# A change to a kernel

A Trainium2 kernel in Tile. Each change is traced through the code before it is run; then its result is given, and at the end why.

## The inputs

From the reference program:

~~~python
D_MODEL = 1024
BATCH = 1
SEQ = 1024
DEPTH = 2
GRID_W = 64
CTX_LEN = 256
N_MIXERS = 3
Q_BLOCK = 128
ROPE_THETA = 10000.0
LN_EPS = 1e-5
RMS_EPS = 1e-6
D_FF = 4 * D_MODEL
MLA_HEADS = 8
MLA_Q_RANK = 512
MLA_KV_RANK = 256
MLA_NOPE = 128
MLA_ROPE = 64
MLA_V = 128
NA_HEADS = 16
NA_HEAD_DIM = D_MODEL // NA_HEADS
NA_WIN_ROWS = 8
NA_WIN_COLS = 16
GQA_HEAD_DIM = 128
GQA_Q_HEADS = D_MODEL // GQA_HEAD_DIM
GQA_KV_HEADS = GQA_Q_HEADS // 4
GQA_GROUP = GQA_Q_HEADS // GQA_KV_HEADS
kernel_name = "hybrid_mla_na_gqa_dit_trunk"
_drawn_inputs = setup_inputs
def setup_inputs(seed: int = 0) -> dict:
    key = jax.random.key(seed)
    ks = iter(jax.random.split(key, 32))
    beta = (8.0 * DEPTH) ** -0.25
    n_a = len(range(0, DEPTH, N_MIXERS))
    n_b = len(range(1, DEPTH, N_MIXERS))
    n_c = len(range(2, DEPTH, N_MIXERS))
    D = D_MODEL
    def nrm(shape, s=1.0):
        return jax.random.normal(next(ks), shape, jnp.float32) * s
    def w(shape, fan_in, g=1.0):
        return nrm(shape, g * fan_in ** -0.5)
    def gain(shape):
        return 1.0 + nrm(shape, 0.05)
    return {
        "x": nrm((BATCH, SEQ, D)),
        "c": nrm((BATCH, D)),
        "ctx": nrm((BATCH, CTX_LEN, D)),
        "c_ctx": nrm((D,)),
        "ada_w": w((DEPTH, D, 6 * D), D),
        "ada_b": nrm((DEPTH, 6 * D), 0.02),
        "ln1_g": gain((DEPTH, D)),
        "ln1_b": nrm((DEPTH, D), 0.02),
        "ln2_g": gain((DEPTH, D)),
        "ln2_b": nrm((DEPTH, D), 0.02),
        "mlp_w1": w((DEPTH, D, D_FF), D),
        "mlp_w2": w((DEPTH, D_FF, D), D_FF, beta),
        "mla_w_dq": w((n_a, D, MLA_Q_RANK), D),
        "mla_q_norm": gain((n_a, MLA_Q_RANK)),
        "mla_w_uq": w((n_a, MLA_Q_RANK, MLA_HEADS * (MLA_NOPE + MLA_ROPE)), MLA_Q_RANK),
        "mla_w_dkv": w((n_a, D, MLA_KV_RANK + MLA_ROPE), D),
        "mla_kv_norm": gain((n_a, MLA_KV_RANK)),
        "mla_w_ukv": w((n_a, MLA_KV_RANK, MLA_HEADS * (MLA_NOPE + MLA_V)), MLA_KV_RANK),
        "mla_w_o": w((n_a, MLA_HEADS * MLA_V, D), MLA_HEADS * MLA_V, beta),
        "na_w_qkv": w((n_b, D, 3 * NA_HEADS * NA_HEAD_DIM), D),
        "na_b_qkv": nrm((n_b, 3 * NA_HEADS * NA_HEAD_DIM), 0.02),
        "na_rpb": nrm((n_b, NA_HEADS, 2 * NA_WIN_ROWS - 1, 2 * NA_WIN_COLS - 1), 0.1),
        "na_w_o": w((n_b, NA_HEADS * NA_HEAD_DIM, D), NA_HEADS * NA_HEAD_DIM, beta),
        "gqa_w_qkv": w((n_c, D, (GQA_Q_HEADS + 2 * GQA_KV_HEADS) * GQA_HEAD_DIM), D),
        "gqa_q_norm": gain((n_c, GQA_HEAD_DIM)),
        "gqa_k_norm": gain((n_c, GQA_HEAD_DIM)),
        "gqa_w_o": w((n_c, GQA_Q_HEADS * GQA_HEAD_DIM, D), GQA_Q_HEADS * GQA_HEAD_DIM, beta),
    }
def setup_inputs(seed=0):
    import zlib
    import numpy as np
    out = dict(_drawn_inputs(seed))
    spreads = {}
    factors = {'mla_w_dq': 2.907,
     'mla_q_norm': 8.0,
     'mla_w_uq': 2.906,
     'mla_kv_norm': 8.0,
     'na_b_qkv': 8.0,
     'na_rpb': 22.166}
    for name, (base, spread) in spreads.items():
        noise = np.random.default_rng([zlib.crc32(name.encode()), seed]).standard_normal(out[name].shape)
        drawn = base * np.exp(spread * noise) if base else spread * noise
        out[name] = __import__('jax').numpy.asarray(drawn.astype(out[name].dtype))
    for name, factor in factors.items():
        out[name] = (out[name] * factor).astype(out[name].dtype)
    return out
~~~

## The kernel

This version passes the check below. Parts that the changes do not touch are left out, as marked.

~~~python
import math
from contextlib import ExitStack
import numpy as np
import concourse.bass as bass
import concourse.tile as tile
from concourse import mybir
from concourse.masks import make_identity
F32 = mybir.dt.float32
F32R = mybir.dt.float32r
AF = mybir.ActivationFunctionType
ALU = mybir.AluOpType
AX = mybir.AxisListType.X
PSUM = bass.MemoryType.PSUM
DRAM = bass.MemoryType.DRAM
P = 128
D = 1024
KD = 8
# ... lines 18 to 20 left out
GR = [(0, 256), (256, 512), (768, 512)]
ALPHA = math.sqrt(2.0)
# ... lines 23 to 26 left out
NFF = 32
# ... lines 28 to 33 left out
class Trunk:
# ... lines 35 to 39 left out
    def f(self, ap):
        return ap.bitcast(F32)
# ... lines 42 to 44 left out
        nc.vector.tensor_tensor(lo, ps, self.f(hi), op=ALU.subtract)
    def split_sb(self, hi, lo, src, hi_eng="act", lo_eng="pool"):
        nc = self.nc
        h = nc.scalar.copy(hi, src) if hi_eng == "act" else nc.vector.tensor_copy(hi, src)
        e = nc.gpsimd if lo_eng == "pool" else nc.vector
        return h, e.tensor_tensor(lo, src, self.f(hi), op=ALU.subtract)
    def mm3(self, out, ah, al, bh, bl, first, last, more=False):
        mm = self.nc.tensor.matmul
        mm(out, lhsT=ah, rhs=bh, start=first, stop=False, skip_group_check=more)
        mm(out, lhsT=ah, rhs=bl, start=False, stop=False, skip_group_check=more)
        return mm(out, lhsT=al, rhs=bh, start=False, stop=last, skip_group_check=more)
# ... lines 56 to 64 left out
        self.dp = es.enter_context(tc.tile_pool(name="dram", bufs=1, space=DRAM))
        self.wp = es.enter_context(tc.tile_pool(name="wring", bufs=1))
# ... lines 67 to 91 left out
    def bank(self, tag, name, shape=(P, 512)):
        return self.psp.tile(list(shape), F32, tag=tag, bufs=2 if tag == "t" else 3, name=name)
    def wload(self, src, shape, nm, hi_eng="act", lo_eng="pool"):
        raw = self.wp.tile(shape, F32, tag="raw", bufs=3, name=f"raw{nm}")
        self.nc.sync.dma_start(raw, src)
        h = self.wp.tile(shape, F32R, tag="wh", bufs=2, name=f"wh{nm}")
        lo = self.wp.tile(shape, F32R, tag="wl", bufs=2, name=f"wl{nm}")
        self.split_sb(h, lo, raw, hi_eng, lo_eng)
        return h, lo
    def mods(self, pool, l, g, early=None):
        nc, a = self.nc, self.a
        box = {}
        first = (l, g) == (0, 0)
# ... lines 105 to 107 left out
        def step(k, hv=0):
            if k == 0:
                box["ps"] = self.bank("u", f"mps{l}{g}{hv}")
            ps = box["ps"]
            if first:
                if k % 2 == 0:
                    w = box["w"] = early(k // 2, hv)
                    src = a["ada_w"][l, k * P:(k + 2) * P, 0:2048].rearrange("(k p) (j c) -> p k j c", p=P, c=512)
                    for kk in range(2):
                        nc.sync.dma_start(w[:, kk], src[:, kk, hv::2, :])
                parts = [box["w"][:, k % 2, j, :] for j in range(2)]
            else:
                w = pool.tile([P, 2048], F32, tag="adaw", bufs=2, name=f"adaw{l}{g}{k}")
                nc.sync.dma_start(w, a["ada_w"][l, k * P:(k + 1) * P, g * 2048:(g + 1) * 2048])
                parts = [w[:, j * 512:(j + 1) * 512] for j in range(4)]
            for j, x in enumerate(parts):
                nc.tensor.matmul(ps[32 * j:32 * j + 32, :], lhsT=self.sT[:, k, :], rhs=x,
                                 start=(k == 0), stop=(k == KD - 1), tile_position=(0, 32 * j))
        def fin(hv=0):
# ... lines 127 to 134 left out
            nc.vector.tensor_tensor(row, box["ps"][0:n, :], bt, op=ALU.add)
            pt = self.bank("t", f"mpt{l}{g}{hv}", (P, 4, P))
# ... lines 137 to 185 left out
        e.tensor_tensor(t1, src, c2, op=ALU.mult)
# ... lines 187 to 196 left out
    def p1(self, es):
# ... lines 198 to 200 left out
        with ExitStack() as q:
            cqp = q.enter_context(tc.tile_pool(name="cqp", bufs=1, reuse_waits="tile"))
# ... lines 203 to 211 left out
            first = self.mods(ap, 0, 0, early)
# ... lines 213 to 216 left out
            with ExitStack() as s:
                wp = s.enter_context(tc.tile_pool(name="wdq", bufs=1))
# ... lines 219 to 225 left out
                for k in range(KD):
                    w = self.wp.tile([P, 832], F32, tag="raw", bufs=3, name=f"wr{k}")
                    ld = nc.sync.dma_start(w, a["wdqkv"][k])
                    h = wp.tile([P, 832], F32R, name=f"wdh{k}")
                    lo = wp.tile([P, 832], F32R, name=f"wdl{k}")
# ... lines 231 to 242 left out
                for sg in range(5):
# ... lines 244 to 250 left out
                    hh, hl = [], []
                    for k in range(KD):
# ... lines 253 to 255 left out
                        lo = wp.tile([P, 256], F32R, tag="hl", bufs=9, name=f"hl{sg}{k}")
# ... lines 257 to 259 left out
                    for tt in range(2):
# ... lines 261 to 265 left out
                        for k in range(KD):
                            wh, wl = wq[k]
                            f0, l0 = k == 0, k == KD - 1
# ... lines 269 to 272 left out
                        st = wp.tile([P, 4], F32, tag="st", bufs=3, name=f"st{t}")
# ... lines 274 to 291 left out
                        pt = self.bank("t", f"pt{t}", (P, 4, P))
# ... lines 293 to 296 left out
                        pt = self.bank("t", f"pu{t}", (P, 4, P))
# ... lines 298 to 302 left out
    def p1b(self):
# ... lines 304 to 308 left out
        with tc.tile_pool(name="p1b", bufs=1, reuse_waits="tile") as sp:
            def pe(hg):
                h, lo = self.wload(a["wuqp"][hg], [P, 4, 256], f"p{hg}")
                for g, (o, n) in enumerate(GR):
# ... lines 313 to 329 left out
                    for hh in range(4):
                        pt = self.bank("t", f"qt{hg}{g}{hh}", (P, 4, P))
# ... lines 332 to 339 left out
            def nope(pr):
                h, lo = self.wload(a["wuqn"][pr], [P, 4, 256], f"n{pr}")
# ... lines 342 to 357 left out
    def attn0(self):
        nc, tc, a = self.nc, self.tc, self.a
        self.od = [self.dp.tile([P, H0, 256], F32, name=f"od{i}") for i in range(5)]
        with ExitStack() as es:
            ap, v0, kp, qp, sp, v1 = (es.enter_context(tc.tile_pool(name=n, bufs=1, reuse_waits="tile"))
                                      for n in ("at0a", "at0v", "at0k", "at0q", "at0", "at0w"))
            def proj(pr):
                wh, wl = self.wload(a["wukv"][pr], [P, 2, 512], f"kv{pr}")
# ... lines 366 to 400 left out
            def softmax(h, t, q, kt, gks):
# ... lines 402 to 404 left out
                st = sp.tile([P, 6], F32, tag="st", bufs=8, name=f"st{h}{t}")
                p = sp.tile([P, NTOK], F32, tag="p", bufs=5, name=f"p{h}{t}")
                for i, gk in enumerate(gks):
# ... lines 408 to 410 left out
                    ph, pl = (x[:, 2, :] for x in self.ck[gk])
# ... lines 412 to 426 left out
            def pv(h, h2, pair, ps_, nb, vs):
                po = self.bank("u", f"po{h}{pair}", (P, 256))
                hs = slice(h2 * P, (h2 + 1) * P)
                for b in range(0, nb, 2):
                    pt = self.bank("t", f"pt{h}{pair}{b}", (P, 2, 2, P))
# ... lines 432 to 435 left out
                    th = sp.tile([P, 2, 256], F32R, tag="th", bufs=6, name=f"th{h}{pair}{b}")
                    tl = sp.tile([P, 2, 256], F32R, tag="tl", bufs=6, name=f"tl{h}{pair}{b}")
# ... lines 438 to 444 left out
            nxt = proj(0)
            todo = list(nxt[2])
            pend = None
            extra = [f for g in range(3) for f in self.mods(ap, 1, g)]
            for h in range(H0):
                pr, h2 = divmod(h, 2)
                if h2 == 0:
                    for f in todo:
                        f()
                    ks, vs, _, todo = nxt
                    todo = list(todo)
                    if pr + 1 < 4:
                        nxt = proj(pr + 1)
# ... lines 458 to 461 left out
                for pair in range(5):
                    pl = [softmax(h, t, qs_[grp_of(t)[0]], ks[h2], [0] if pair == 0 else [0, 1, 2])
# ... lines 464 to 476 left out
    def bcast(self, pool, src, nm, tag=None):
# ... lines 478 to 480 left out
    def normalise(self, pool, t, z, xh, halves=None, parts=1):
        nc = self.nc
        st = pool.tile([P, 2, 6], F32, tag="bn", bufs=2, name=f"bn{t}")
# ... lines 484 to 494 left out
    def to_hT(self, pool, tag, xhs, pair, hs, nm):
# ... lines 496 to 498 left out
        for k2 in range(KD // 2):
            pt = self.bank("t", f"ht{nm}{pair}{k2}", (P, 2, 256))
            for c in range(2):
                for i in range(2):
                    k = k2 * 2 + c
                    nc.tensor.transpose(pt[:, c, i * P:(i + 1) * P], xhs[i][:, k * P:(k + 1) * P], self.ident)
            for c in range(2):
                k = k2 * 2 + c
                tmp = pool.tile([P, tag[1]], F32, tag=tag[0], bufs=3, name=f"htmp{nm}{pair}{k}")[:, 0:256]
                nc.scalar.activation(tmp, pt[:, c, :], AF.Identity, scale=hs[:, 0, k:k + 1], bias=hs[:, 1, k:k + 1])
                h, lo = hT[k]
                self.split_sb(h[:, off:off + 256], lo[:, off:off + 256], tmp, hi_eng="dve", lo_eng="pool" if k % 2 else "dve")
    def to_hF(self, xhs, pair, hs, nm):
        nc = self.nc
        g, off = grp_of(pair * 2)
        if g not in self.hf:
            self.hf[g] = self.hfp.tile([P, KD, GR[g][1]], F32, name=f"hf{nm}{g}")
        for k2 in range(KD // 2):
            pt = self.bank("t", f"ht{nm}{pair}{k2}", (P, 2, 256))
            for c in range(2):
                for i in range(2):
                    k = k2 * 2 + c
                    nc.tensor.transpose(pt[:, c, i * P:(i + 1) * P], xhs[i][:, k * P:(k + 1) * P], self.ident)
            for c in range(2):
                k = k2 * 2 + c
                nc.scalar.activation(self.hf[g][:, k, off:off + 256], pt[:, c, :], AF.Identity,
                                     scale=hs[:, 0, k:k + 1], bias=hs[:, 1, k:k + 1])
    def hT_tiles(self, g, pair, nm):
        n = GR[g][1]
        key = (nm, g)
        pool = self.hp0 if g == 0 else self.hp
        if key not in self.hT:
            self.hT[key] = [tuple(pool.tile([P, n], F32R, tag=f"hT{g}_{k}_{b}", bufs=1, name=f"hT{nm}{g}{k}{b}")
                                  for b in range(2)) for k in range(KD)]
        return self.hT[key]
    def wo(self, l, w_dram, resid, hsi, nm, pools=None):
        nc, tc, a = self.nc, self.tc, self.a
        pairs = list(range(5)) if l == 0 else list(range(1, 5))
        self.x1 = {}
        with ExitStack() as es:
            def pool(n):
                return es.enter_context(tc.tile_pool(name=f"{n}{l}", bufs=1, reuse_waits="tile"))
            wp, op = pools or (pool("wow"), pool("woo"))
            sp = pool("wo")
            w = []
            def load_w(k):
                wr = self.wp.tile([P, D], F32, tag="raw", bufs=3, name=f"wor{l}{k}")
                nc.sync.dma_start(wr, w_dram[k * P:(k + 1) * P, :])
                h = wp.tile([P, D], F32R, name=f"woh{l}{k}")
                lo = wp.tile([P, D], F32R, name=f"wol{l}{k}")
                self.split_sb(h, lo, wr, lo_eng="pool" if k % 2 else "dve")
                w.append((h, lo))
            def load_o(t):
                pair, i = divmod(t, 2)
                o = self.wp.tile([P, KD, P], F32, tag="raw", bufs=3, name=f"or{l}{t}")
                nc.sync.dma_start(o, self.od[pair][:, :, i * P:(i + 1) * P])
                oh = op.tile([P, KD, P], F32R, tag="oh", bufs=2, name=f"oh{l}{t}")
                ol = op.tile([P, KD, P], F32R, tag="ol", bufs=2, name=f"ol{l}{t}")
                self.split_sb(oh, ol, o, lo_eng="dve")
                return oh, ol
            gates, os_ = {}, {}
# ... lines 560 to 563 left out
            if l == 1:
                lg = self.bcast(sp, a["ln2_g"][0], "wolg")
                lb = self.bcast(sp, a["ln2_b"][0], "wolb")
            def load_x(t):
                x = sp.tile([P, D], F32, tag="xr", bufs=4, name=f"xr{l}{t}")
                nc.sync.dma_start(x, resid(t))
                if l == 1:
                    nc.gpsimd.tensor_tensor(x, x, lg, op=ALU.mult)
                    nc.vector.tensor_tensor(x, x, lb, op=ALU.add)
                return x
            def mm(t, o, pys, k):
                for n in range(2):
                    ns = slice(n * 512, (n + 1) * 512)
                    self.mm3(pys[n], o[0][:, k, :], o[1][:, k, :], w[k][0][:, ns], w[k][1][:, ns],
                             k == 0, k == KD - 1)
            def banks(t):
                return [self.bank("ud"[n], f"py{l}{t}{n}") for n in range(2)]
            for pair in pairs:
                v = 1 if pair == 0 else 0
                if v not in gates:
                    gates[v] = self.bcast(sp, self.grow[l][0][v], f"g1{l}{v}", "gate")
                xhs = []
                for i in range(2):
# ... lines 587 to 636 stand in the diff
            split("S2")
# ... lines 638 to 752 stand in the diff
        pairs = list(range(5)) if l == 0 else list(range(1, 5))
        with ExitStack() as es:
            def pool(n, st=es, **kw):
                return st.enter_context(tc.tile_pool(name=f"{n}{l}", bufs=1, reuse_waits="tile", **kw))
            up, yp, ep = pool("du"), pool("dy"), pool("de")
            top = ExitStack()
            rp, xp = pool("dr", top), pool("dx", top)
            y = {t: yp.tile([P, D], F32, name=f"y{l}{t}") for p in pairs for t in (2 * p, 2 * p + 1)}
            gates, aff = {}, []
            def gate(v):
                if v not in gates:
                    gates[v] = self.bcast(ep, self.grow[l][1][v], f"g2{l}{v}", f"row{v}")
                return gates[v]
            def weights(bi, fs):
                ws = []
                for i, f in enumerate(fs):
                    wr = self.wp.tile([P, D], F32, tag="raw", bufs=3, name=f"w2r{l}{f}")
# ... lines 770 to 776 stand in the diff
                    ws.append((h, lo))
                return ws
            def residual(t):
                if not aff:
                    for n in ("ln1_g", "ln1_b"):
                        x = self.bcast(rp, a[n][l], f"{n}{l}", f"row{len(aff)}")
                        nc.vector.tensor_scalar(x, x, ALPHA, None, op0=ALU.mult)
                        aff.append(x)
                x = ep.tile([P, D], F32, tag="xr", bufs=2, name=f"xa{l}{t}")
                nc.sync.dma_start(x, self.x1[t])
                nc.gpsimd.tensor_tensor(x, x, aff[0], op=ALU.mult)
                nc.gpsimd.tensor_tensor(x, x, aff[1], op=ALU.add)
                self.x1[t] = self.dp.tile([P, D], F32, name=f"x1e{l}{t}")
                nc.scalar.dma_start(self.x1[t], x)
            def prep(t, v):
                x = ep.tile([P, D], F32, tag="xr", bufs=2, name=f"xq{l}{t}")
                nc.sync.dma_start(x, self.x1[t])
                nc.gpsimd.tensor_tensor(y[t], y[t], gate(v), op=ALU.mult)
                nc.vector.tensor_tensor(y[t], y[t], x, op=ALU.add)
            fin = []
            def emit(t):
                if not fin:
                    fin.append(self.bcast(ep, a["ln2_g"][l], f"ln2g{l}", "row1"))
                    fin.append(self.bcast(ep, a["ln2_b"][l], f"ln2b{l}", "row2"))
                cut = 640 if t == 7 else 512
                parts = [(nc.vector, slice(0, cut)), (nc.vector if t == 9 else nc.gpsimd, slice(cut, D))]
                for e, sl in parts:
                    e.tensor_tensor(y[t][:, sl], y[t][:, sl], fin[0][:, sl], op=ALU.mult)
                    e.tensor_tensor(y[t][:, sl], y[t][:, sl], fin[1][:, sl], op=ALU.add)
                    if t == 9:
                        nc.scalar.dma_start(self.out[(t - 2) * P:(t - 1) * P, sl], y[t][:, sl])
                if t < 9:
                    nc.scalar.dma_start(self.out[(t - 2) * P:(t - 1) * P, :], y[t])
            def load(bi, fs, p):
                g, off = grp_of(2 * p)
                u = up.tile([P, 4, 2, 256], F32R, tag="ub", bufs=3, name=f"ub{l}{bi}{p}")
                for i, f in enumerate(fs):
                    nc.sync.dma_start(self.f(u[:, i]), self.ud[f][g][:, :, off:off + 256])
                return u
            def products(bi, t, i, u, w2, n):
                ns = slice(n * 512, (n + 1) * 512)
                sl = slice(i * P, (i + 1) * P)
                py = self.bank("ud"[n], f"py{l}{bi}{t}{n}")
                for c, (wh, wl) in enumerate(w2):
                    self.mm3(py, u[:, c, 0, sl], u[:, c, 1, sl], wh[:, ns], wl[:, ns], c == 0, c == len(w2) - 1)
                return py, ns
            order = sorted(y)
            f = 0
            blocks = []
# ... lines 826 to 831 stand in the diff
                if final:
                    top.close()
                    if hpools:
                        hpools()
# ... lines 836 to 842 stand in the diff
                            pys = [products(bi, t, i, u, w2, n) for n in range(2)]
                            def half(n, t=t, pys=pys):
                                py, ns = pys[n]
                                if l == 1:
                                    nc.vector.tensor_tensor(y[t][:, ns], py, y[t][:, ns], op=ALU.add)
                                    return
                                ty = ep.tile([P, 512], F32, tag="r", bufs=2, name=f"ty{l}{t}{n}")
                                nc.vector.tensor_tensor(ty, py, gates[v][:, ns], op=ALU.mult)
                                nc.gpsimd.tensor_tensor(y[t][:, ns], y[t][:, ns], ty, op=ALU.add)
                            self.normalise(ep, f"{l}m{t}", y[t], y[t], half, 2 if l == 1 and t == 9 else 1)
                            if l == 1:
                                emit(t)
                                continue
                            if t >= 2:
                                self.x2[t] = self.dp.tile([P, D], F32, name=f"x2d{t}")
                                nc.scalar.dma_start(self.x2[t], y[t])
                            if i == 1:
                                self.to_hT(ep, ("htmp", 256), [y[t - 1], y[t]], p, self.hs[1][v], nm2)
                            continue
                        for n in range(2):
                            py, ns = products(bi, t, i, u, w2, n)
                            if bi == 0:
                                nc.scalar.copy(y[t][:, ns], py)
                            else:
                                nc.vector.tensor_tensor(y[t][:, ns], py, y[t][:, ns], op=ALU.add)
                        if bi == len(blocks) - 2:
                            prep(t, v)
                    if nw is None and not final:
                        nw = weights(bi + 1, blocks[bi + 1])
                    if 1 <= bi < len(blocks) - 2 and order:
                        residual(order.pop(0))
                w2 = nw
    def attn1(self, nm, last):
        nc, tc, a = self.nc, self.tc, self.a
        self.od = [None] + [self.dp.tile([P, KD, 256], F32, name=f"oe{i}") for i in range(1, 5)]
        hf = (slice(0, 64), slice(64, 128))
        with ExitStack() as es:
            qp, kp, vp, sp = (es.enter_context(tc.tile_pool(name=n, bufs=1, reuse_waits="tile"))
                              for n in ("at1q", "at1k", "at1v", "at1"))
            def project(p):
                ws, qS = {}, {}
                kS = kp.tile([P, 2, NTOK], F32R, tag="kS", bufs=2, name=f"kS{p}")
                vS = vp.tile([P, 10, 2, P], F32R, tag="vS", bufs=2, name=f"vS{p}")
                def mm(s, g):
                    n = GR[g][1]
                    if s not in ws:
                        ws[s] = self.wload(a["nqkv"][s, p], [P, KD, P], f"n{p}{s}")
                    pj = self.bank("u", f"nj{p}{s}{g}")
                    hT = self.hT[(nm, g)]
                    wh, wl = ws[s]
                    for k in range(KD):
                        if k in (2, 4, 6):
                            yield
                        self.mm3(pj[:, 0:n], wh[:, k, :], wl[:, k, :], hT[k][0], hT[k][1], k == 0, k == KD - 1)
                    tmp = sp.tile([P, 512], F32, tag="jt", bufs=2, name=f"njt{p}{s}{g}")
# ... lines 898 to 904 left out
                def query(g):
                    x = yield from mm(0, g)
                    q = qp.tile([P, 2, 2, 512], F32R, tag="qS", bufs=3, name=f"qS{p}{g}")
                    for b in range(2):
                        d, e = hf[b], hf[1 - b]
                        nc.vector.tensor_copy(q[d, b, 0, :], x[d, :])
                        nc.gpsimd.tensor_tensor(q[d, b, 1, :], x[d, :], self.f(q[d, b, 0, :]), op=ALU.subtract)
                        nc.scalar.copy(q[e, b, 1, :], self.f(q[d, b, 0, :]))
                        nc.vector.tensor_copy(q[e, b, 0, :], self.f(q[d, b, 1, :]))
                    qS[g] = q
                def key(g):
                    o, n = GR[g]
                    x = yield from mm(1, g)
                    for b in range(2):
                        d, e = hf[b], hf[1 - b]
                        nc.vector.tensor_copy(kS[d, b, o:o + n], x[d, :])
                        nc.gpsimd.tensor_tensor(kS[e, b, o:o + n], x[d, :], self.f(kS[d, b, o:o + n]),
                                                op=ALU.subtract)
                def val(g):
                    o, n = GR[g]
                    x = yield from mm(2, g)
                    pt = self.bank("t", f"nvt{p}{g}", (P, 4, P))
                    m = n // P
                    for i in range(m):
                        nc.tensor.transpose(pt[:, i, :], x[:, i * P:(i + 1) * P], self.ident)
                    src = pt[:, 0:m, :].rearrange("p t (h d) -> p t h d", h=2)
# ... lines 931 to 956 left out
                st = sp.tile([P, 6], F32, tag="st", bufs=8, name=f"nst{p}{b}{j}")
# ... lines 958 to 981 left out
            def fill():
                def step():
                    while todo and next(todo[0], 0) == 0:
                        todo.pop(0)
                self.after(step, self.mark)
            def transposes(p, half, b, pi, pps):
                nm_ = f"{p}{half}{b}"
                if pi == 0:
                    acc["tc"] = [sp.tile([P, 2, 512], F32R, tag=f"tc{x}", bufs=1, name=f"tc{nm_}{x}")
                                 for x in range(2)]
                    acc["tl"] = [sp.tile([P, 12, P], F32R, tag=f"tl{x}", bufs=1, name=f"tl{nm_}{x}")
                                 for x in range(2)]
                tc_, tl_ = acc["tc"], acc["tl"]
                pt = self.bank("t", f"npt{nm_}{pi}", (P, 2, 2, P))
# ... lines 996 to 999 left out
                csl = slice(pi * 256, (pi + 1) * 256)
                self.split_ps(tc_[0][:, :, csl], tc_[1][:, :, csl], pt.rearrange("p c i q -> p c (i q)"))
                for i in range(2):
# ... lines 1003 to 1005 left out
                    pt = self.bank("t", f"nqt{nm_}{j}", (P, 4, P))
                    for c in range(nk):
                        self.mark = nc.tensor.transpose(pt[:, c, :], pps[i][:, 256 + c * P:256 + (c + 1) * P],
# ... lines 1009 to 1012 left out
                    self.split_ps(d[0], d[1], pt[:, 0:nk, :])
            def values(p, half, b, cur, ot):
                qS, kS, vS = cur
                nm_ = f"{p}{half}{b}"
                tc_, tl_ = acc["tc"], acc["tl"]
                po = self.bank("u", f"npo{nm_}")
# ... lines 1019 to 1031 left out
                d, e = hf[b], hf[1 - b]
                to = sp.tile([P, 512], F32, tag="jt", bufs=2, name=f"nto{nm_}")
                nc.scalar.copy(to[d, :], po[e, :])
                nc.vector.tensor_tensor(ot[d, :], po[d, :], to[d, :], op=ALU.add)
# ... lines 1036 to 1038 left out
            def drain():
                for _ in todo.pop(0):
                    pass
            cur, early, late = project(0)
            todo = [early]
            drain()
            ots = {}
            def finish(p, half, b, pi, pps, cur, late):
                transposes(p, half, b, pi, pps)
                if pi == 1:
                    if half == 0 and b == 0 and todo and todo[0] is late:
                        drain()
                    if b == 0:
                        ots[half] = sp.tile([P, 512], F32, tag="ot", bufs=1, name=f"not{p}{half}")
                    values(p, half, b, cur, ots[half])
            pend = None
            for p in range(8):
                if p:
                    if todo:
                        drain()
                    cur, late = nxt, nlate
                todo.append(late)
                if p < 7:
                    nxt, early, nlate = project(p + 1)
                    todo.append(early)
                gms = [load_bias(p, b) for b in range(2)]
                for half in range(2):
                    for b in range(2):
                        for pi in range(2):
                            if half == 1 and b == 0 and pi == 0 and p == 7:
                                last()
                            pps = scores(p, half, b, pi, cur, gms[b])
                            fill()
                            if pend is not None:
                                finish(*pend, late)
                            pend = (p, half, b, pi, pps, cur)
            finish(*pend, late)
    def run(self, es):
        a, tc = self.a, self.tc
        self.setup(es)
        with ExitStack() as s:
            self.p1(s)
            self.attn0()
        def pool(st, name, **kw):
            return st.enter_context(tc.tile_pool(name=name, bufs=1, reuse_waits="tile", **kw))
        self.hT = {}
        h, w = ExitStack(), ExitStack()
        def hpools():
# ... lines 1087 to 1109 stand in the diff
    d = {}
    idx = np.arange(NLAT)
    col8, r, c = idx // 128, (idx % 128) // 8, idx % 8
    perm = r * 64 + col8 * 8 + c
    tok = np.concatenate([f("ctx")[0], f("x")[0][perm]], 0)
    d["xtok"] = tok.reshape(10, P, D)
    d["xT"] = tok.reshape(5, 256, KD, P).transpose(0, 3, 2, 1)
    d["cvec"] = np.stack([f("c")[0], f("c_ctx")], 0).reshape(2, KD, P).transpose(2, 1, 0)
    d["ada_w"] = f("ada_w")
    d["adab0"] = np.repeat(f("ada_b")[0, :2048].reshape(2, 2, 512), 32, axis=0)
    d["adab"] = np.repeat(f("ada_b").reshape(2, 3, 4, 512), 32, axis=2)
    ln = np.stack([np.stack([f(n + "_g"), f(n + "_b")], 1) for n in ("ln1", "ln2")], 1)
    d["lncols"] = ln.reshape(4, 2, KD, P)[[0, 1, 2, 3]].transpose(3, 0, 1, 2)
    for n in ("ln1_g", "ln1_b", "ln2_g", "ln2_b"):
        d[n] = f(n)
    d["bqkv"] = f("na_b_qkv")[0].reshape(24, P).T
    half = np.arange(16, dtype=np.float32)
    freqs = (np.float32(10000.0) ** (-half / np.float32(16))).astype(np.float32)
    ang = np.stack([(perm // 64).astype(np.float32)[:, None] * freqs,
                    (perm % 64).astype(np.float32)[:, None] * freqs], 1)
    cos, sin = np.cos(ang).astype(np.float32), np.sin(ang).astype(np.float32)
# ... lines 1131 to 1142 left out
    d["w1"] = f("mlp_w1").reshape(2, KD, P, NFF, P).transpose(0, 3, 2, 1, 4)
# ... lines 1144 to 1162 left out
def kernel(**inputs):
# ... lines 1164 to 1169 left out
    out = nc.dram_tensor("out_0", (NLAT, D), F32, kind="ExternalOutput").ap()
    with _tile.TileContext(nc, schedule_with_timeline_sim=True) as tc, ExitStack() as es:
        Trunk(tc, aps, out).run(es)
# ... lines 1173 to 1176 left out
    return got[back].reshape(1, NLAT, D)
~~~

## The check

Each version is built for the chip and then run in the instruction-level simulator with its race detector on. The run must end, and the outputs must be finite and agree with the reference within bounds. A version can fail by a data race, a semaphore race, a deadlock, NaN or inf, wrong values, a read of memory that it has not written, or a refusal by the build. The simulator fills memory that was never written with NaN and refuses most reads of bytes that still belong to an earlier tile. Tile gives a tile its slot at its first write; tiles of one tag take their slots in the order in which the code first writes them, while other ready work may be reordered; a deadlock over slots is found when the kernel is built.

## Change 1, to the kernel above

~~~diff
--- before.py
+++ after.py
@@ -587,50 +587,147 @@
                     t = pair * 2 + i
                     x = load_x(t)
                     o = os_.pop(t) if t in os_ else load_o(t)
+                    if t == 9:
+                        next(self.upg)
                     pys = banks(t)
                     for k in range(KD):
                         mm(t, o, pys, k)
-                    ty = sp.tile([P, D], F32, tag="ty", bufs=1, name=f"ty{l}{t}")
                     for n in range(2):
                         ns = slice(n * 512, (n + 1) * 512)
-                        nc.vector.tensor_tensor(ty[:, ns], pys[n], gates[v][:, ns], op=ALU.mult)
-                    nc.vector.scalar_tensor_tensor(x, x, ALPHA, ty, op0=ALU.mult, op1=ALU.add)
+                        ty = sp.tile([P, 512], F32, tag="ty", bufs=1, name=f"ty{l}{t}{n}")
+                        nc.vector.tensor_tensor(ty, pys[n], gates[v][:, ns], op=ALU.mult)
+                        nc.vector.scalar_tensor_tensor(x[:, ns], x[:, ns], ALPHA, ty, op0=ALU.mult, op1=ALU.add)
                     self.normalise(sp, f"{l}a{t}", x, x)
                     xhs.append(x)
                     self.x1[t] = self.dp.tile([P, D], F32, name=f"x1d{l}{t}")
                     nc.scalar.dma_start(self.x1[t], x)
                 self.to_hF(xhs, pair, self.hs[hsi][v], nm)
-    def mlp(self, l, nm, nm2, front, hpools=None):
-        self.ud = [[self.dp.tile([P, 2, n], F32, name=f"ud{l}_{f}_{g}") for g, (o, n) in enumerate(GR)]
-                   for f in range(NFF)]
-        self.up(l, nm, front)
-        self.down(l, nm, nm2, hpools)
-    def up(self, l, nm, front):
+                if pair == 2:
+                    next(self.upg)
+    def mlp(self, l, first, nm2, hpools=None):
+        for _ in self.upg:
+            pass
+        first.close()
+        self.down(l, nm2, hpools)
+    def up(self, l, pool, front):
         nc, tc, a = self.nc, self.tc, self.a
+        A, B, T, raws = {}, {}, {}, {}
+        NP = NFF // 2
+        blk = {}
+        def blocks(g, names):
+            for i, n in enumerate(names):
+                blk[n] = self.hf[g][:, i % 2 * 4:i % 2 * 4 + 4]
+        def opnd(p, n, tags=None):
+            A[n] = [p.tile([P, 4, 512], F32R, tag=f"{t}{l}", bufs=1, name=f"{n}{b}{l}")
+                    for b, t in zip("hl", tags or (n + "h", n + "l"))]
+        def split(n):
+            for j in range(0, 4, 2):
+                self.split_sb(A[n][0][:, j:j + 2], A[n][1][:, j:j + 2], blk[n][:, j:j + 2], lo_eng="dve")
+        def comb(o, x, y, op):
+            for j in range(0, 4, 2):
+                nc.vector.tensor_tensor(blk[o][:, j:j + 2], blk[x][:, j:j + 2], blk[y][:, j:j + 2], op=op)
+        def load(fp, i):
+            f = 2 * fp + i
+            r = self.wp.tile([P, KD, P], F32, tag="raw", bufs=3, name=f"w1r{l}{f}")
+            nc.sync.dma_start(r, a["w1"][l, f])
+            raws[fp, i] = r
+        def pair(ring, fp, n):
+            p, tags = (self.wp, ("wh", "wl")) if ring == "w" else (self.ws, ("th", "tl"))
+            return [p.tile([P, KD, P], F32R, tag=t, bufs=2, name=f"{t}{l}{fp}{n}") for t in tags]
+        def halves(fp, names, h, lo):
+            for i, n in enumerate(names):
+                B[fp, n] = (h[:, 4 * i:4 * i + 4], lo[:, 4 * i:4 * i + 4])
+        def X(fp, ring="w"):
+            h, lo = pair(ring, fp, "x")
+            self.split_sb(h, lo, raws[fp, 0])
+            halves(fp, ("11", "21"), h, lo)
+        def Y(fp):
+            h, lo = pair("w", fp, "y")
+            s = slice(0, 8) if l == 0 or fp == 0 else slice(4, 8)
+            self.split_sb(h[:, s], lo[:, s], raws[fp, 1][:, s])
+            halves(fp, ("12", "22"), h, lo)
+        def Ta(fp):
+            t = tp.tile([P, KD, P], F32, tag="ta", bufs=1, name=f"ta{l}{fp}")
+            r0, r1 = raws[fp, 0], raws[fp, 1]
+            nc.vector.tensor_tensor(t[:, 0:4], r1[:, 0:4], r0[:, 0:4], op=ALU.subtract)
+            nc.vector.tensor_tensor(t[:, 4:8], r1[:, 4:8], t[:, 0:4], op=ALU.subtract)
+            T[fp] = t[:, 4:8]
+            h, lo = pair("s", fp, "a")
+            self.split_sb(h, lo, t)
+            halves(fp, ("T1", "T2"), h, lo)
+        def Tb(fp):
+            t = tp.tile([P, KD, P], F32, tag="tb", bufs=1, name=f"tb{l}{fp}")
+            r0, r1 = raws[fp, 0], raws[fp, 1]
+            nc.vector.tensor_tensor(t[:, 0:4], r1[:, 4:8], r1[:, 0:4], op=ALU.subtract)
+            nc.vector.tensor_tensor(t[:, 4:8], r0[:, 4:8], T[fp], op=ALU.subtract)
+            h, lo = pair("s", fp, "b")
+            self.split_sb(h, lo, t)
+            halves(fp, ("T3", "T4"), h, lo)
+        def prod(ps, w, x, first, last):
+            for k in range(4):
+                self.mm3(ps, w[0][:, k, :], w[1][:, k, :], x[0][:, k, :], x[1][:, k, :],
+                         first and k == 0, k == 3, not first)
+        def put(u, f, g):
+            nc.scalar.copy(u[:, 0], self.f(u[:, 1]))
+            nc.vector.tensor_tensor(u[:, 1], self.f(u[:, 1]), self.f(u[:, 0]), op=ALU.subtract)
+            nc.scalar.dma_start(self.ud[f][g], self.f(u))
+        def out_tile(n, nm_):
+            return ep.tile([P, 2, 512], F32R, tag="uhl", bufs=6, name=f"uhl{nm_}")[:, :, 0:n]
+        def from_ps(ps, f, g, u):
+            r = self.f(u[:, 1])
+            nc.scalar.activation(r, ps, AF.Relu)
+            nc.vector.scalar_tensor_tensor(r, ps, 0.0, r, op0=ALU.max, op1=ALU.mult)
+            put(u, f, g)
+        def from_sb(ps, x, f, g, nm_):
+            u = out_tile(512, nm_)
+            r = self.f(u[:, 1])
+            nc.vector.tensor_tensor(r, ps, x, op=ALU.add)
+            nc.scalar.activation(r, r, AF.Relu)
+            nc.scalar.activation(r, r, AF.Square)
+            put(u, f, g)
+        blocks(1, ("A11", "A12", "S2", "S4"))
+        for n in ("A11", "A12"):
+            opnd(pool, n)
+            split(n)
+        yield
+        load(0, 0)
+        load(0, 1)
+        X(0)
+        Y(0)
+        yield
         with ExitStack() as es:
-            def pool(n, st=es, **kw):
-                return st.enter_context(tc.tile_pool(name=f"{n}{l}", bufs=1, reuse_waits="tile", **kw))
-            ap = pool("ma", side="right")
-            A = {}
-            for n in ("A11", "S2", "S1", "S3", "A12", "A22", "S4"):
-                A[n] = [ap.tile([P, 4, 512], F32R, name=f"{n}{b}{l}") for b in "hl"]
+            ap = es.enter_context(tc.tile_pool(name=f"ma{l}", bufs=1, reuse_waits="tile", side="right"))
+            px = ap.tile([P, 512], F32, name=f"p1x{l}")
+            names = ("A21", "A22", "S2", "S1", "S3")
             if l == 0:
-                hc = [ap.tile([P, KD, 256], F32R, name=f"hc{b}") for b in "hl"]
-            x0, x1 = self.hf[1], self.hf[2]
-            blk = {"A11": x0[:, 0:4], "A12": x0[:, 4:8], "A21": x1[:, 0:4], "A22": x1[:, 4:8], "S3": x1[:, 0:4],
-                   "S1": x1[:, 4:8], "S2": x0[:, 0:4], "S4": x0[:, 4:8]}
-            def split(n):
-                for j in range(0, 4, 2):
-                    self.split_sb(A[n][0][:, j:j + 2], A[n][1][:, j:j + 2], blk[n][:, j:j + 2], lo_eng="dve")
-            def comb(o, x, y, op):
-                for j in range(0, 4, 2):
-                    nc.vector.tensor_tensor(blk[o][:, j:j + 2], blk[x][:, j:j + 2], blk[y][:, j:j + 2], op=op)
-            split("A11")
-            split("A12")
-            if l == 0:
-                for j in range(0, 8, 4):
-                    self.split_sb(hc[0][:, j:j + 4], hc[1][:, j:j + 4], self.hf[0][:, j:j + 4], lo_eng="dve")
+                ev = [ap.tile([P, 4, 512], F32R, tag=f"ev{i}", bufs=1, name=f"ev{l}{i}") for i in range(2)]
+                for n in names:
+                    opnd(ap, n)
+            else:
+                opnd(ap, "S3")
+                for n in names[:4]:
+                    opnd(ap, n)
+                ev = [ap.tile([P, 4, 512], F32R, tag=f"ev{i}", bufs=1, name=f"ev{l}{i}") for i in range(2)]
+            ev = [e[:, 2 * i:2 * i + 2] for e in ev for i in range(2)]
+            blocks(2, ("A21", "A22", "S3", "S1"))
+            split("A21")
             split("A22")
+            load(1, 0)
+            X(1, "s")
+            load(1, 1)
+            def plain(q, f, g, w, x, u):
+                for i in range(2):
+                    prod(q, B[0, w[i]], A[x[i]], i == 0, i == 1)
+                from_ps(q, f, g, u)
+            plain(self.bank("u", f"pl{l}0"), 0, 1, ("11", "21"), ("A11", "A12"), ev[0])
+            plain(self.bank("d", f"pl{l}1"), 1, 1, ("12", "22"), ("A11", "A12"), ev[1])
+            pa = self.bank("u", f"pl{l}2")
+            prod(pa, B[1, "11"], A["A11"], True, False)
+            nc.scalar.copy(px, pa)
+            prod(pa, B[1, "21"], A["A12"], False, True)
+            from_ps(pa, 2, 1, ev[2])
+            plain(self.bank("d", f"pl{l}3"), 0, 2, ("11", "21"), ("A21", "A22"), ev[3])
+            plain(self.bank("u", f"pl{l}4"), 1, 2, ("12", "22"), ("A21", "A22"), ev[0])
             comb("S1", "A21", "A22", ALU.add)
             comb("S3", "A11", "A21", ALU.subtract)
             comb("S2", "S1", "A11", ALU.subtract)
@@ -638,115 +735,71 @@
             split("S1")
             split("S3")
             comb("S4", "A12", "S2", ALU.subtract)
+            opnd(ap, "S4", ("A21h", "A21l"))
             split("S4")
+            if l == 0:
+                hc = [ap.tile([P, KD, 256], F32R, tag=f"ev{i}", bufs=1, name=f"hc{i}") for i in range(2)]
+                for j in range(0, 8, 4):
+                    self.split_sb(hc[0][:, j:j + 4], hc[1][:, j:j + 4], self.hf[0][:, j:j + 4], lo_eng="dve")
             front.close()
-            tp, ep = pool("mT"), pool("me")
-            def prepare(fp):
+            tp, ep = (es.enter_context(tc.tile_pool(name=f"{n}{l}", bufs=1, reuse_waits="tile")) for n in ("mT", "me"))
+            def ctx(fp, n, w0, w1):
+                if l:
+                    return
+                f = 2 * fp + n
+                for k in range(KD):
+                    w = B[fp, w0 if k < 4 else w1]
+                    self.mm3(pt[:, n, :], w[0][:, k % 4, :], w[1][:, k % 4, :], hc[0][:, k, :], hc[1][:, k, :],
+                             k == 0, k == KD - 1)
+                from_ps(pt[:, n, :], f, 0, out_tile(256, f"x{fp}{n}"))
+            if l == 0:
+                pt = self.bank("t", "st0", (P, 2, 256))
+                ctx(0, 0, "11", "21")
+                ctx(0, 1, "12", "22")
+            for f in (Ta, Tb, Y):
+                f(1)
+            for fp in range(1, NP):
                 f0, f1 = 2 * fp, 2 * fp + 1
-                raw = []
-                for f in (f0, f1):
-                    r = self.wp.tile([P, KD, P], F32, tag="raw", bufs=3, name=f"w1r{l}{f}")
-                    nc.sync.dma_start(r, a["w1"][l, f])
-                    raw.append(r)
-                B = {}
-                b11, b21, b12, b22 = raw[0][:, 0:4], raw[0][:, 4:8], raw[1][:, 0:4], raw[1][:, 4:8]
-                T = {}
-                def pair(p, tags, n):
-                    return [p.tile([P, KD, P], F32R, tag=t, bufs=2, name=f"{t}{l}{fp}{n}") for t in tags]
-                def X():
-                    h, lo = pair(self.wp, ("wh", "wl"), "x")
-                    self.split_sb(h, lo, raw[0])
-                    B["11"], B["21"] = (h[:, 0:4], lo[:, 0:4]), (h[:, 4:8], lo[:, 4:8])
-                def Y():
-                    h, lo = pair(self.wp, ("wh", "wl"), "y")
-                    s = slice(0, 8) if l == 0 else slice(4, 8)
-                    self.split_sb(h[:, s], lo[:, s], raw[1][:, s])
-                    B["12"], B["22"] = (h[:, 0:4], lo[:, 0:4]), (h[:, 4:8], lo[:, 4:8])
-                def Ta():
-                    t = tp.tile([P, KD, P], F32, tag="ta", bufs=1, name=f"ta{l}{fp}")
-                    nc.vector.tensor_tensor(t[:, 0:4], b12, b11, op=ALU.subtract)
-                    nc.vector.tensor_tensor(t[:, 4:8], b22, t[:, 0:4], op=ALU.subtract)
-                    T["2"] = t[:, 4:8]
-                    h, lo = pair(self.ws, ("th", "tl"), "a")
-                    self.split_sb(h, lo, t)
-                    B["T1"], B["T2"] = (h[:, 0:4], lo[:, 0:4]), (h[:, 4:8], lo[:, 4:8])
-                def Tb():
-                    t = tp.tile([P, KD, P], F32, tag="tb", bufs=1, name=f"tb{l}{fp}")
-                    nc.vector.tensor_tensor(t[:, 0:4], b22, b12, op=ALU.subtract)
-                    nc.vector.tensor_tensor(t[:, 4:8], b21, T["2"], op=ALU.subtract)
-                    h, lo = pair(self.ws, ("th", "tl"), "b")
-                    self.split_sb(h, lo, t)
-                    B["T3"], B["T4"] = (h[:, 0:4], lo[:, 0:4]), (h[:, 4:8], lo[:, 4:8])
-                return B, [Ta, X, Tb, Y]
-            def prod(ps, w, x, first, last):
-                for k in range(4):
-                    self.mm3(ps, w[0][:, k, :], w[1][:, k, :], x[0][:, k, :], x[1][:, k, :],
-                             first and k == 0, k == 3, not first)
-            def put(src, f, g, n, nm_):
-                uhl = ep.tile([P, 2, 512], F32R, tag="uhl", bufs=4, name=f"uhl{nm_}")
-                nc.scalar.copy(uhl[:, 0, 0:n], src)
-                nc.vector.tensor_tensor(uhl[:, 1, 0:n], src, self.f(uhl[:, 0, 0:n]), op=ALU.subtract)
-                nc.scalar.dma_start(self.ud[f][g], self.f(uhl[:, :, 0:n]))
-            def from_ps(ps, f, g, n, nm_):
-                r = ep.tile([P, 512], F32, tag="c", bufs=4, name=f"r{nm_}")[:, 0:n]
-                nc.scalar.activation(r, ps, AF.Relu)
-                nc.vector.scalar_tensor_tensor(r, ps, 0.0, r, op0=ALU.max, op1=ALU.mult)
-                put(r, f, g, n, nm_)
-            def from_sb(ps, x, f, g, nm_):
-                c = ep.tile([P, 512], F32, tag="c", bufs=4, name=f"c{nm_}")
-                nc.vector.tensor_tensor(c, ps, x, op=ALU.add)
-                nc.scalar.activation(c, c, AF.Relu)
-                nc.scalar.activation(c, c, AF.Square)
-                put(c, f, g, 512, nm_)
-            B, todo = prepare(0)
-            for i in (1, 0, 2, 3):
-                todo[i]()
-            for fp in range(NFF // 2):
-                f0, f1 = 2 * fp, 2 * fp + 1
-                nxt, todo = prepare(fp + 1) if fp + 1 < NFF // 2 else (None, [lambda: None] * 4)
+                todo = []
+                if fp + 1 < NP:
+                    for i in range(2):
+                        load(fp + 1, i)
+                    todo = [lambda f=f: f(fp + 1) for f in (Ta, X, Tb, Y)]
+                def step():
+                    if todo:
+                        todo.pop(0)()
                 pa, pb, pc = (self.bank("ud"[fp % 2], f"s{x}{l}{fp}") for x in "abc")
                 def sb(n):
                     return ep.tile([P, 512], F32, tag=n, bufs=1, name=f"{n}{l}{fp}")
-                def ctx(n, w0, w1):
-                    if l:
-                        return
-                    for k in range(KD):
-                        w = B[w0] if k < 4 else B[w1]
-                        self.mm3(pt[:, n, :], w[0][:, k % 4, :], w[1][:, k % 4, :], hc[0][:, k, :], hc[1][:, k, :],
-                                 k == 0, k == KD - 1)
-                    from_ps(pt[:, n, :], 2 * fp + n, 0, 256, f"x{fp}{n}")
                 if l == 0:
                     pt = self.bank("t", f"st{fp}", (P, 2, 256))
-                prod(pa, B["11"], A["A11"], True, False)
-                p1 = sb("p1")
-                nc.scalar.copy(p1, pa)
-                if fp == 0:
-                    prod(pa, B["21"], A["A12"], False, True)
-                    from_ps(pa, f0, 1, 512, f"a{l}{fp}")
-                    ctx(0, "11", "21")
-                prod(pb, B["T2"], A["S2"], True, False)
+                p1 = px
+                if fp > 1:
+                    prod(pa, B[fp, "11"], A["A11"], True, False)
+                    p1 = sb("p1")
+                    nc.scalar.copy(p1, pa)
+                prod(pb, B[fp, "T2"], A["S2"], True, False)
                 u2 = sb("u2")
                 nc.vector.tensor_tensor(u2, pb, p1, op=ALU.add)
-                prod(pc, B["T1"], A["S1"], True, False)
-                todo[0]()
-                prod(pb, B["T3"], A["S3"], False, False)
+                prod(pc, B[fp, "T1"], A["S1"], True, False)
+                step()
+                prod(pb, B[fp, "T3"], A["S3"], False, False)
                 u3 = sb("u3")
                 nc.vector.tensor_tensor(u3, pb, p1, op=ALU.add)
                 from_sb(pc, u3, f1, 2, f"d{l}{fp}")
-                if fp:
-                    prod(pa, B["21"], A["A12"], False, True)
-                    from_ps(pa, f0, 1, 512, f"a{l}{fp}")
-                    ctx(0, "11", "21")
-                todo[1]()
-                prod(pb, B["T4"], A["A22"], False, True)
+                if fp > 1:
+                    prod(pa, B[fp, "21"], A["A12"], False, True)
+                    from_ps(pa, f0, 1, out_tile(512, f"a{l}{fp}"))
+                    ctx(fp, 0, "11", "21")
+                step()
+                prod(pb, B[fp, "T4"], A["A22"], False, True)
                 from_sb(pb, p1, f0, 2, f"c{l}{fp}")
-                todo[2]()
-                prod(pc, B["22"], A["S4"], False, True)
+                step()
+                prod(pc, B[fp, "22"], A["S4"], False, True)
                 from_sb(pc, u2, f1, 1, f"b{l}{fp}")
-                ctx(1, "12", "22")
-                todo[3]()
-                B = nxt
-    def down(self, l, nm, nm2, hpools):
+                ctx(fp, 1, "12", "22")
+                step()
+    def down(self, l, nm2, hpools):
         nc, tc, a = self.nc, self.tc, self.a
         self.x2 = {}
         sizes = [2, 4, 4, 4, 4, 4, 4, 2, 4]
@@ -770,7 +823,7 @@
                     nc.sync.dma_start(wr, a["mlp_w2"][l, f * P:(f + 1) * P, :])
                     if l == 1 and bi == len(sizes) - 1:
                         nc.gpsimd.tensor_tensor(wr, wr, gate(0), op=ALU.mult)
-                    p, tags, n = (xp, ("xh", "xl"), 4) if bi % 2 else ((self.wp, ("wh", "wl"), 2) if i < 2 else
+                    p, tags, n = (xp, ("xh", "xl"), 4) if bi % 2 else ((self.wp, ("wh", "wl"), 2) if i % 2 else
                                                                       (self.ws, ("th", "tl"), 2))
                     h, lo = (p.tile([P, D], F32R, tag=t, bufs=n, name=f"w2{t}{l}{f}") for t in tags)
                     self.split_sb(h, lo, wr)
@@ -826,6 +879,7 @@
             for n in sizes:
                 blocks.append(list(range(f, f + n)))
                 f += n
+            us = {p: load(0, blocks[0], p) for p in pairs[:3]}
             w2 = weights(0, blocks[0])
             for bi, fs in enumerate(blocks):
                 final = bi == len(blocks) - 1
@@ -836,7 +890,7 @@
                 nw = None
                 for p in pairs:
                     v = 1 if p == 0 else 0
-                    u = load(bi, fs, p)
+                    u = us.pop(p) if p in us else load(bi, fs, p)
                     for i in range(2):
                         t = 2 * p + i
                         if final:
@@ -1087,23 +1141,27 @@
             self.hp = pool(h, "hT", side="right")
             self.hp0 = pool(h, "hT0", side="right")
         def front(l):
-            st, f = ExitStack(), ExitStack()
+            self.ud = [[self.dp.tile([P, 2, n], F32, name=f"ud{l}_{f}_{g}") for g, (o, n) in enumerate(GR)]
+                       for f in range(NFF)]
+            st, m, f = ExitStack(), ExitStack(), ExitStack()
             self.ws = pool(st, f"ws{l}")
+            first = pool(m, f"mA{l}")
             self.hfp, self.hf = pool(f, f"hf{l}"), {}
-            return st, f
-        st, f = front(0)
+            self.upg = self.up(l, first, f)
+            return st, m
+        st, m = front(0)
         self.wo(0, a["w_o0"], lambda t: a["xtok"][t], 0, "m0")
-        self.mlp(0, "m0", "a1", f, hpools)
+        self.mlp(0, m, "a1", hpools)
         st.close()
         box = []
         def last():
             h.close()
             box.extend(pool(w, n, side="right") for n in ("wow1", "woo1"))
         self.attn1("a1", last)
-        st, f = front(1)
+        st, m = front(1)
         self.wo(1, a["w_o1"], lambda t: self.x2[t], 2, "m1", box)
         w.close()
-        self.mlp(1, "m1", None, f)
+        self.mlp(1, m, None)
         st.close()
 def layout(i):
     f = lambda n: np.asarray(i[n])
~~~

### Trace

1. The diff in order.
 - `wo`: calls `next(self.upg)` before the products of t=9 and after pair 2. `ty` shrinks from [P,1024] to [P,512] per half, tag "ty", bufs=1.
 - `mlp`: drains the generator, closes the `mA` pool, calls `down`.
 - `up` becomes a generator with two yields. A11 and A12 move to `mA`; raw loads, X, Y, Ta and Tb are keyed by fp; `ev` tiles are added; S4 takes the A21 tags and hc the `ev` tags.
 - fp=0 becomes plain products in banks u/d, and part of fp=1 is hoisted. The loop starts at fp=1, with `uhl` bufs=6 and updated in place.
 - `down`: the wh/th choice goes by `i % 2`, and three `u` loads are issued early.
 - `front` creates `ud`, pool `mA` and the generator.

2. Generator trips. The first `next` comes at the end of pair 2. `GR[1]` is (256, 512), which is pairs 1 and 2, so `hf[1]` is full when `split("A11")` reads it, for l=1 too (pairs 1 to 4). The second `next`, at t=9, touches only `raw`, `wh` and `wl`. The drain in `mlp` follows pair 4, so `hf[2]` is full. Both yields are consumed.

3. Pool nesting. The left side opens ws, mA, hf, then the wo pools. These close first, then hf by `front.close()`, then mT and me open and close with `es`, then `first.close()`. `ma` is on the right, and for l=1 `w.close()` precedes it. The order is last in, first out.

4. Block aliases. `i % 2 * 4` gives A11 and S2 columns 0:4 and A12 and S4 columns 4:8 of hf[1], and A21/S3 and A22/S1 of hf[2]. These match the removed table. S1 overwrites A22 after `split("A22")`; S3 reads A21 before overwriting it in place; S2 reads A11 after S3 has done so. The values hold.

5. Does S4 in the A21 slot destroy a live operand? The last A21 reads are pl3 and pl4, written before `opnd(ap, "S4", ...)`. The loop reads only A11, A12, A22 and S1 to S4. hc (8 KiB) in the `ev` slots (4*512*4 = 8 KiB) follows the last `ev` use, pl4 in ev[0]. The second write of ev[0] waits through the tile tracker for the first DMA's read. Both reuses are ordered.

6. Rings. wh: X(0), Y(0), then Y(1) takes X(0)'s slot, whose last reader `ctx(0, 0, "11", "21")` is already emitted. th: X(1), Ta(1), then Tb(1) takes X(1)'s slot; its readers `prod(pa, B[1, "11"], ...)` and `B[1, "21"]` are emitted earlier. raw: r00, r01, r10, then r11 in r00's slot, r20 in r01's, r21 in r10's; r10 is last read by Tb(1), before the loop. No slot waits on a later instruction. After that Tb(1), no read of `B[1,"11"]` follows in the code, which raises a question about the context product of fp=1.

7. Output coverage for image groups. f=0: g1 from pl0, g2 from pl3. f=1: g1 from pl1, g2 from pl4. f=2: g1 from `from_ps(pa, 2, 1, ev[2])`, g2 from `from_sb(pb, p1, f0, 2, ...)`. f=3: g2 from pc with u3, g1 from pc with u2. At fp=1 `p1 = px` holds product 11 copied before the second product is accumulated. Middle trip fp=8 and last trip fp=15 write f0 and f1 in g1 and g2, and at fp=15 `todo` is empty and `step()` does nothing. Groups 1 and 2 are complete.

8. Output coverage for group 0 at l=0. `ctx` writes `ud[2*fp+n][0]`. Before the loop: `ctx(0, 0, "11", "21")` and `ctx(0, 1, "12", "22")`, so f=0 and f=1. Trip fp=1: `ctx(fp, 0, "11", "21")` stands inside `if fp > 1:` and is skipped; `ctx(fp, 1, "12", "22")` writes f=3. Trip fp=2 writes f=4 and f=5, and fp=15 writes f=30 and f=31. Is f=2 written elsewhere? The hoisted part for fp=1 has `from_ps(pa, 2, 1, ev[2])`, which is group 1. At that point hc does not exist. No line stores to `self.ud[2][0]`. The old code ran `ctx(0, ...)` on every trip through one of two branches.

9. Is `ud[2][0]` read? `down` at l=0 has pairs 0 to 4 and sizes [2, 4, ...], so block 1 is f=2..5. `load(1, [2,3,4,5], 0)` has `grp_of(0)` = group 0 and issues `nc.sync.dma_start(self.f(u[:, i]), self.ud[f][g][:, :, off:off + 256])` with f=2, g=0. That reads a [P,2,256] DRAM tile which `front` has only declared. `products` then multiplies it into y[0] and y[1]. The context rows feed layer 1's keys and values, so the bytes are not dead.

10. In-place `put`. Relu writes r, VectorE squares it, ScalarE rounds it into u[:,0], and VectorE subtracts into u[:,1]. Each operand is one PSUM input or SBUF, legal for these engines, and tracked dependencies order them. `from_sb` has one PSUM input. These close.

11. Space in wo at l=0, in KiB: ws 16, mA 32, hf 40, w 64, oh/ol 16, xr 16, ty 2, one gate 4, wp 28, that is 218 plus constants. The removed up code at l=0 already reached 128 + 40 + 16 + 28 = 212 if ws is counted before its first use, and 210 in its loop with ws in use. So the Trainium skill's figure of about 208 KiB usable does not describe the limit this builder applied to the passing code. The setup lines and the pool sizing rule are left out, so the exact margin cannot be formed. A refusal for space remains possible but unproven.

12. `down`. The early loads take three `ub` slots (bufs=3) for p=0..2 and are popped in order, and the fourth waits for the first to be read. They read f=0 and f=1 only, all written. With four chunks, `i % 2` gives two wh and two th. Block 0 has one of each, within bufs=2.

13. Forecast. The certain fault is the missing context product for f=2: on every schedule block 1 of `down` at layer 0 reads DRAM that nothing has written. NaN in the output would follow from the same read, so the unwritten read ranks first. The SBUF total in wo is the main competing, uncertain cause.

Verdict before the run: it reads memory that it has not written, or goes out of bounds (chance of passing: 4 in 100).

### Result

The version produced NaN or inf.

~~~text
NonfiniteError: ud0_2_0_8226 has 65536 nan elements, 100%
~~~

## Trying a fix

Steps 8 and 9 found it: `ud0_2_0` is layer 0, f=2, group 0, and 65536 is 128*2*256, the whole tile. The repair must supply `ctx(1, 0, "11", "21")` after `hc` exists; here it comes before `Tb(1)` takes the slot of `X(1, "s")`.

~~~diff
--- before.py
+++ after.py
@@ -757,4 +757,6 @@
                 ctx(0, 0, "11", "21")
                 ctx(0, 1, "12", "22")
+                pt = self.bank("t", "st1", (P, 2, 256))
+                ctx(1, 0, "11", "21")
             for f in (Ta, Tb, Y):
                 f(1)
@@ -772,5 +774,5 @@
                 def sb(n):
                     return ep.tile([P, 512], F32, tag=n, bufs=1, name=f"{n}{l}{fp}")
-                if l == 0:
+                if l == 0 and fp > 1:
                     pt = self.bank("t", f"st{fp}", (P, 2, 256))
                 p1 = px
~~~

The added call stores f=2, group 0 while both weight halves of `X(1, "s")` are live, and `Tb(1)` then waits for those reads. The tile `st1` stays open until `ctx(1, 1, "12", "22")` fills its other half, within the two "t" slots, and `st2` takes the slot of `st0`. No SBUF tile tag or size is added. The remaining risk is a value error or race that the NaN hid, which the printed ring orders do not suggest. Chance of passing: 90 in 100.

The patched version passed the check.

The run confirms that the patched version passes in the simulator; it was not run on a chip. The patch cures the fault, since the missing product is now computed and stored, and `st1` is shared with `ctx(1, 1, ...)` as in later trips. Nothing of the change is given up; `Tb(1)` only waits for the reads of its slot. By the printed code the same call could also stand before `ctx(0, 0, ...)`. Neither hunk was tested alone.

## Why change 1 failed

The deciding rule, that each tile read must first be stored, comes from the code; the NaN fill is the simulator's. Before the change, `ctx(0, "11", "21")` ran on every trip, in the `if fp == 0:` or the `if fp:` branch, and so stored each even f of group 0. On a chip (not run) the code would multiply leftover DRAM bytes into the context rows, so it would be harmed too.

The trace in hindsight. The forecast was right about the cause; steps 8 and 9 decided it, and both hold.

Step 13 is false in "so the unwritten read ranks first": the check reported NaN, which the step had put second. Step 12's "for p=0..2" holds at layer 0 only: at layer 1 `pairs` starts at 1, so `pairs[:3]` gives p=1..3, which does no harm. The sums of step 11, 218, 212 and 210 KiB, recount correctly.

The result settles step 11's open doubt, which rested on left-out setup lines and an unprinted pool sizing rule: the failing version was built and reached the simulator, so space did not stop it. The patched version passes with the slot reuse of steps 5, 6 and 12 unchanged, and no second fault showed.

To carry over. When a change peels the first trips out of a loop and guards lines with a condition such as `if fp > 1:`, list every (f, group) output for the peeled trips and find the store of each before the consumer's load.
